# A change to a kernel

A Trainium2 kernel in raw Bass. Each change is traced through the code before it is run; then its result is given, and at the end why.

## The inputs

From the reference program:

~~~python
D_MODEL = 1024
BATCH = 1
SEQ = 512
DEPTH = 2
PLE_DIM = 256
D_FF = 2816
ROPE_THETA = 10000.0
EPS = 1e-6
NEG = -1e30
Q_BLOCK = 128
S5_WIDTH = 512
S5_GROUP = 16
S5_GROUPS = S5_WIDTH // S5_GROUP
S5_STATE = 64
NSA_HEADS = 8
NSA_KV_HEADS = 2
NSA_GQA = NSA_HEADS // NSA_KV_HEADS
NSA_HEAD_DIM = 64
CMP_LEN = 32
CMP_STRIDE = 16
SEL_BLOCK = 64
SEL_TOP = 16
WINDOW = 512
FORCE_BONUS = 1000.0
NSA_Q = NSA_HEADS * NSA_HEAD_DIM
NSA_KV = NSA_KV_HEADS * NSA_HEAD_DIM
EVEN_SIZES = (S5_WIDTH, NSA_Q, NSA_KV, NSA_KV, NSA_KV, NSA_KV, NSA_KV, NSA_KV, 3 * NSA_HEADS)
EVEN_IN = sum(EVEN_SIZES)
EVEN_MIX = S5_WIDTH + NSA_Q
MLA_HEADS = 16
MLA_LATENT = 256
MLA_ROPE = 32
MLA_V_DIM = 64
IDX_HEADS = 8
IDX_DIM = 64
DSA_TOP = 256
ODD_SIZES = (MLA_HEADS * MLA_LATENT, MLA_HEADS * MLA_ROPE, MLA_LATENT, MLA_ROPE, IDX_HEADS * IDX_DIM, IDX_DIM, IDX_HEADS)
ODD_IN = sum(ODD_SIZES)
ODD_MIX = MLA_HEADS * MLA_V_DIM
kernel_name = "hybrid_s5_nsa_dsa_macaron_trunk"
~~~

The reference program's inputs, by name, type and shape:

~~~text
x: float32 [1, 512, 1024]
p: float32 [2, 1, 512, 256]
norm_g: float32 [2, 8, 1024]
ffn1_w_in: float32 [2, 1024, 5632]
ffn1_w_out: float32 [2, 2816, 1024]
ffn2_w_in: float32 [2, 1024, 5632]
ffn2_w_out: float32 [2, 2816, 1024]
ple_w_gate: float32 [2, 1024, 1024]
ple_w_proj: float32 [2, 256, 1024]
ev_w_in: float32 [1, 1024, 1816]
ev_w_out: float32 [1, 1024, 1024]
s5_a_re: float32 [1, 32, 64]
s5_a_im: float32 [1, 32, 64]
s5_b_re: float32 [1, 32, 64, 16]
s5_b_im: float32 [1, 32, 64, 16]
s5_c_re: float32 [1, 32, 16, 64]
s5_c_im: float32 [1, 32, 16, 64]
s5_log_dt: float32 [1, 32]
s5_d: float32 [1, 512]
s5_w_glu: float32 [1, 512, 512]
nsa_pe_k: float32 [1, 32, 64]
nsa_pe_v: float32 [1, 32, 64]
nsa_wk1: float32 [1, 2048, 64]
nsa_wk2: float32 [1, 64, 64]
nsa_wv1: float32 [1, 2048, 64]
nsa_wv2: float32 [1, 64, 64]
od_w_in: float32 [1, 1024, 5480]
od_kv_norm: float32 [1, 256]
od_w_uv: float32 [1, 16, 256, 64]
od_w_out: float32 [1, 1024, 1024]
~~~

## The kernel

This version passes the check below. Parts that the changes do not touch are left out, as marked.

~~~python
from contextlib import ExitStack, contextmanager
import numpy as np
import concourse.bass as bass
from concourse import mybir
F32 = mybir.dt.float32
F32R = mybir.dt.float32r
BF16 = mybir.dt.bfloat16
ALU = mybir.AluOpType
ACT = mybir.ActivationFunctionType
AX = mybir.AxisListType
P = 128
T = 512
D = 1024
DC = D // P
FF = 2816
FC = FF // P
# ... lines 17 to 20 left out
BANKS = 4
TT = T // P
NEG = -1e30
HD = 64
STATES = 64
PAIRS = 16
# ... lines 27 to 36 left out
CMP = 31
CMP_STRIDE = 16
CMP_LEN = 32
# ... lines 40 to 44 left out
STOP = None
def plan_of(stop):
    steps = []
    for layer in range(2):
        g = 8 * layer
        steps += [("norm_in", g), ("ffn", 2 * layer), ("norm_out", g + 1, 0.5), ("mark", f"h{layer}a"),
                  ("norm_in", g + 2), ("even", 0) if layer == 0 else ("odd", 0), ("norm_out", g + 3, 1.0),
                  ("mark", f"h{layer}b"),
                  ("norm_in", g + 4), ("ffn", 2 * layer + 1), ("norm_out", g + 5, 0.5), ("mark", f"h{layer}c"),
                  ("norm_in", g + 6), ("ple", layer), ("norm_out", g + 7, 1.0), ("mark", f"h{layer}d")]
# ... lines 55 to 58 left out
    def __init__(self, engine, semaphore, start=0):
        self.engine, self.semaphore, self.n, self.local = engine, semaphore, start, 0
    def by(self, instruction, k=1):
        instruction.then_inc(self.semaphore, k)
        self.n, self.local = self.n + k, self.local + k
        return self
    def past(self, k=1):
        self.n, self.local = self.n + k, self.local + k
        return self
    def wait(self, back=0):
        self.engine.wait_ge(self.semaphore, self.n - back)
        return self
@contextmanager
def looped(engine, trips, per, unit=None, units=0, out=None, outs=0):
# ... lines 73 to 88 left out
class Feed:
# ... lines 90 to 93 left out
    def arrivals(self):
        n = 16 * (self.u // SLOTS + 1)
        return n if self.it is None else self.it * (16 * self.per // SLOTS) + n
# ... lines 97 to 104 left out
UNITS = {"ffn": 2 * FC + FO * DC, "even": 12 + 3 + 2 + DC, "odd": 12 + 2 + 2 * 16 + DC, "ple": DC + 2}
def trunk(nc, ap):
    plan = plan_of(STOP)
    n_units = sum(UNITS.get(step[0], 0) for step in plan) + (4 if STOP and STOP[-1] != "d" else 0)
    with ExitStack() as ctx:
        def sb(name, shape, dt=F32):
            return ctx.enter_context(nc.sbuf_tensor(name, shape, dt))
        def sem(name):
            return ctx.enter_context(nc.semaphore(name))
        h = sb("h", [P, DC, T])
        raw = sb("raw", [P, SLOTS, UNIT])
        w_hi = sb("w_hi", [P, SLOTS, UNIT], F32R)
        w_lo = sb("w_lo", [P, SLOTS, UNIT], F32R)
        sg = sb("sg", [P, 2, T])
        ssum = sb("ssum", [P, T])
        std = sb("std", [P, T])
        rstd = sb("rstd", [P, T])
        tmp = sb("tmp", [P, 2, T])
# ... lines 123 to 128 stand in the diff
        stat = sb("stat", [P, 3, 24])
        sq = sg
        hn_at = nc.sbuf_base
        sb("hn_region", [P, 2 * DC, T])
        arena_at = nc.sbuf_base
        ARENA = 2 * FC * T * 4
        sb("arena", [P, 2 * FC, T])
        def placed(name, offset, shape, dt=F32, base=None):
            size = 4 * int(np.prod(shape[1:])) if dt is not BF16 else 2 * int(np.prod(shape[1:]))
            assert base is not None or offset + size <= ARENA, name
            return nc.alloc_sbuf_tensor_at(name, shape, dt, offset=(arena_at if base is None else base) + offset)
        KB = 1024
        hn = (placed("hn_hi", 0, [P, DC, T], F32R, hn_at), placed("hn_lo", 16 * KB, [P, DC, T], F32R, hn_at))
        y = placed("y", 0, [P, DC, T], F32, hn_at)
        s5w = placed("s5w", 0, [P, 16, T], F32, hn_at)
        hid = (placed("hid_hi", 0, [P, FC, T], F32R), placed("hid_lo", 44 * KB, [P, FC, T], F32R))
        gate = placed("gate", 0, [P, DC, T])
        p_raw = placed("p_raw", 16 * KB, [P, 2, T])
# ... lines 147 to 149 left out
        c_all = placed("c_all", 28 * KB, [P, 4, 2, 4, P])
        z_cut = (placed("z_hi", 28 * KB, [P, 4, T], F32R), placed("z_lo", 36 * KB, [P, 4, T], F32R))
        mixed = (placed("ev_hi", 44 * KB, [P, DC, T], F32R), placed("ev_lo", 60 * KB, [P, DC, T], F32R))
        ev_rot = placed("ev_rot", 60 * KB, [P, 2, T])
        ev_turn = placed("ev_turn", 64 * KB, [P, P])
# ... lines 155 to 159 left out
        cmp_stage = small_tile("cmp_stage", [P, T])
        cmp_mask = small_tile("cmp_mask", [P, TT, P], BF16)
        row_valid = small_tile("row_valid", [P, TT])
        pe_t = small_tile("pe_t", [P, 2, CMP_LEN])
# ... lines 164 to 173 left out
        b_cur = sb("b_cur", [P, 2, P])
# ... lines 175 to 185 left out
        b_raw = b_t = s5w[:, 14:16, :]
# ... lines 187 to 198 left out
        od_rot = placed("od_rot", 56 * KB, [P, 4, T])
        od_turn = placed("od_turn", 64 * KB, [P, 2, P])
        q_idx_t = placed("q_idx", 72 * KB, [P, 4, T])
        od_work = placed("od_work", 80 * KB, [P, 4, T])
        kv_gain = sb("kv_gain", [P, 2])
        w_idx = sb("w_idx", [P, DC, IDX_HEADS])
        w_idx_cut = (sb("w_idx_hi", [P, DC, IDX_HEADS], F32R), sb("w_idx_lo", [P, DC, IDX_HEADS], F32R))
        idx_w = sb("idx_w", [P, TT - 1, IDX_HEADS])
        top8 = sb("top8", [P, 8])
        count = sb("count", [P, 2])
# ... lines 209 to 215 left out
        banks = ctx.enter_context(nc.psum_tensor("banks", [P, BANKS, T], F32))
        total = ctx.enter_context(nc.psum_tensor("total", [P, T], F32))
        xb = ctx.enter_context(nc.psum_tensor("xb", [P, 3, T], F32))
        scores = [xb[:, 0, :], xb[:, 1, :]]
# ... lines 220 to 226 stand in the diff
        unit_done = sem("unit_done")
        bank_free = sem("bank_free")
        val_raw = sem("val_raw")
        val_hi = sem("val_hi")
        val_cut = sem("val_cut")
        hid_hi_done = sem("hid_hi_done")
        hid_done = sem("hid_done")
# ... lines 234 to 242 left out
        dve_step = sem("dve_step")
# ... lines 244 to 279 left out
        EVEN_ROPED = [4, 5, 6, 7, 8, 10, 11]
        def dsa_items():
            return [(qt + 1, j, qt, 0) for j in range(4) for qt in range(TT)]
        def nsa_items():
# ... lines 284 to 296 stand in the diff
        def _(sp):
            for buf, name in CONSTS:
                sp.dma_start(buf, ap[name]).then_inc(consts_in, 16)
# ... lines 300 to 311 left out
            ups = sum(DC for s in plan if s[0] == "norm_out")
# ... lines 313 to 317 left out
        def _(pe):
            raise_first(pe, "pe")
            free, totals = Steps(pe, bank_free), Steps(pe, total_step)
            done, feed = Steps(pe, unit_done), Steps(pe, w_lo_done)
            h_squares, added = Steps(pe, h_squared), Steps(pe, y_added)
            stds, vals, hids = Steps(pe, std_done), Steps(pe, val_cut), Steps(pe, hid_done)
# ... lines 324 to 326 left out
            def passes(dst, a, b, first, last):
                for n, (s, m) in enumerate(((0, 0), (0, 1), (1, 0))):
                    ins = nc.tensor.matmul(dst, a[s], b[m], start=(first and n == 0), stop=(last and n == 2))
                return ins
            def take_unit():
                feed.past().wait()
                slot = unit.slot()
                unit.next()
                return w_hi[:, slot, :], w_lo[:, slot, :]
            def next_bank():
# ... lines 337 to 355 stand in the diff
                if totals.n:
                    stds.past().wait()
# ... lines 358 to 361 left out
            def norm_out():
                added.past(DC).wait()
# ... lines 364 to 382 stand in the diff
                    for o in range(4):
                        bank = next_bank()
                        for k in range(2):
                            ins = passes(banks[:, bank, :], cut(w, slice(None), slice(k * T + o * P, k * T + (o + 1) * P)),
                                         cut(p_cut, slice(None), k, slice(None)), k == 0, k == 1)
                    done.by(ins)
# ... lines 389 to 399 left out
            def s5_inputs():
                pe.wait_ge(dve_asks, 4)
                for c in range(2):
                    for q in range(4):
                        last = nc.tensor.transpose(xb[:, c, q * P:(q + 1) * P], b_bar[:, c, q * P:(q + 1) * P], ident[:, :])
                small.by(last)
                taken.past().wait()
            def s5_drive(j):
# ... lines 408 to 411 left out
                for c in range(2):
                    last = nc.tensor.matmul(banks[:, c, :], b_cur[rows, c, :], u_cur[rows, :], start=True, stop=True,
                                            tile_position=(32 * j, 0))
                bus.by(last)
            def s5_output(j):
# ... lines 417 to 419 left out
                for c in range(2):
                    last = nc.tensor.matmul(banks[:, 3, :], c_cur[:, c, j, :], xs[c], start=(j == 0 and c == 0),
                                            stop=(j == 3 and c == 1))
                pairs.by(last)
                if j == 3:
                    s5ys.past()
            def compress():
                pe.wait_ge(stage_in, 16 * len(EVEN_FIRST))
                for b in range(2):
                    pe.wait_ge(blk_done, b + 1)
                    for l in range(CMP_LEN):
                        last = nc.tensor.matmul(xb[:, b, 0:CMP], w1[b][:, l, :], blk[b][:, l, :],
                                                start=(l == 0), stop=(l == CMP_LEN - 1))
                    small.by(last)
# ... lines 434 to 444 left out
            def attention_item(n, items, value, probs):
                if 0 <= n - 1 < len(items):
# ... lines 447 to 450 left out
                    for b in range(w):
                        last = nc.tensor.transpose(flipped[m % 2][:, b * P:(b + 1) * P], probs[:, m % 2, b * P:(b + 1) * P],
                                                   ident[:, :])
                    flips.by(last)
# ... lines 455 to 458 left out
            def nsa_and_s5():
                items = nsa_items()
                with looped(pe, 4, {scored: 24, exped: 24, probd: 24, flips: 24, fliptaken: 24, pvs: 24,
                                    qs: 1, vals: 1, curs: 1, bus: 4, states: 4, pairs: 4, s5ys: 1}) as j:
                    qs.past().wait()
                    def score(n):
# ... lines 465 to 470 left out
                        mask = cmp_mask[:, qt, :] if br == 0 else causal_b[:, :]
                        scored.by(nc.tensor.matmul(dst[:, (w - 1) * P:w * P], ident_b[:, :], mask, start=False, stop=True))
                    def value(m):
                        w, half, qt, br = items[m]
                        cols = slice(HD * half, HD * half + HD)
                        if half == 0 and qt == 0 and br == 0:
                            vals.wait()
                        for b in range(w):
                            v = v_cmp[:, cols] if br == 0 else v_tm[:, b, (br - 1) * P + cols.start:(br - 1) * P + cols.stop]
                            last = nc.tensor.matmul(banks[cols, 2, qt * P:(qt + 1) * P], v,
                                                    s5w[:, 12 + m % 2, b * P:(b + 1) * P], start=(br == 0),
                                                    stop=(br == 2 and b == w - 1), tile_position=(0, HD * half))
                        pvs.by(last)
                    scores_of(0, items, score)
                    for n in range(len(items) + 2):
# ... lines 486 to 488 left out
                            s5_drive(n // 6)
                        if n % 6 == 1 and n > 6:
# ... lines 491 to 501 stand in the diff
                        turn(roped_chunks.index(r), turner_of(r))
                    if c in roped_chunks:
                        seen.append(c)
                all_taken()
                r = seen.pop()
# ... lines 507 to 513 stand in the diff
                    w = take_unit()
                    for t in range(TT):
                        for k in range(kn):
                            ins = passes(banks[:, tiles[t], 0:TM],
                                         cut(hn, slice(None), 3 * part + k, slice(t * P, (t + 1) * P)),
                                         cut(w, slice(None), slice(k * TM, (k + 1) * TM)),
                                         part == 0 and k == 0, part == 2 and k == kn - 1)
                    done.by(ins)
# ... lines 522 to 526 left out
                vals.past(4).wait()
                pe.wait_ge(s5_y_taken, s5ys.n)
                for _ in range(2):
                    w = take_unit()
                    for o in range(2):
                        bank = next_bank()
                        for k in range(4):
                            ins = passes(banks[:, bank, :], cut(w, slice(None), slice((2 * k + o) * P, (2 * k + o + 1) * P)),
                                         cut(z_cut, slice(None), k, slice(None)), k == 0, k == 3)
                    done.by(ins)
# ... lines 537 to 543 stand in the diff
                    for k in range(DC):
                        last = passes(xb[:, 2, 8 * t:8 * t + 8], cut(hn, slice(None), k, slice((1 + t) * P, (2 + t) * P)),
                                      cut(w_idx_cut, slice(None), k, slice(None)), k == 0, k == DC - 1)
                small.by(last)
# ... lines 548 to 561 left out
                vals.past(2).wait()
                for _ in range(2):
                    w = take_unit()
                    for t in range(TT):
                        bank = next_bank()
                        for k in range(2):
                            ins = passes(banks[:, bank, :], cut(c_cut, slice(None), k, slice(t * P, (t + 1) * P)),
                                         cut(w, slice(None), slice(k * T, (k + 1) * T)), k == 0, k == 1)
                    done.by(ins)
# ... lines 571 to 574 left out
                vals.wait()
                dense(DC, od_mixed)
            def dsa():
                items = dsa_items()
                with looped(pe, 4, {scored: 16, exped: 16, probd: 16, flips: 16, fliptaken: 16, pvs: 16,
                                    qs: 1, vals: 2, feed: 8, done: 8, free: 8}, unit, 8, out, 8) as it:
                    ws = {}
                    def project_part(j, part):
                        o, upper = part // 2, part % 2
                        if not upper:
                            ws[o] = take_unit()
# ... lines 586 to 588 left out
                        for k in range(4 * upper, 4 * upper + 4):
                            last = passes(banks[:, o, :], cut(ws[o], slice(None), slice(k * P, (k + 1) * P)),
                                          cut(hn, slice(None), k, slice(None)), k == 0, k == DC - 1)
                        if upper:
                            done.by(last)
                    def score_of(n):
                        w, j, qt, _ = items[n]
# ... lines 596 to 613 left out
                    def value(m):
                        w, j, qt, _ = items[m]
                        cols = slice(HD * (j % 2), HD * (j % 2) + HD)
                        if qt == 0 and j % 2 == 0:
                            if j:
                                pe.wait_ge(val_cut, vals.n - 1)
                            else:
                                vals.wait()
                            vals.past()
                        for b in range(w):
                            last = nc.tensor.matmul(banks[cols, 2 + j // 2, qt * P:(qt + 1) * P],
                                                    v_cur[:, b, HD * j:HD * j + HD], od_probs[:, 2 + m % 2, b * P:(b + 1) * P],
                                                    start=(b == 0), stop=(b == w - 1), tile_position=(0, HD * (j % 2)))
                        pvs.by(last)
                    for part in range(4):
                        project_part(0, part)
# ... lines 630 to 642 left out
            stages = {"norm_in": norm_in, "norm_out": norm_out, "ffn": ffn, "even": even, "odd": odd, "ple": ple}
            for step in plan:
                stages[step[0]]()
        @block.scalar
        def _(act):
            raise_first(act, "act")
            free, done = Steps(act, bank_free), Steps(act, unit_done)
# ... lines 650 to 656 left out
            def cut_unit():
                if unit.it is None and unit.u >= n_units:
# ... lines 659 to 663 left out
            def used(n=1, wait=True):
                for _ in range(n):
                    done.past().wait()
# ... lines 667 to 672 stand in the diff
                        act.wait_ge(x_in, 16 * DC)
                    else:
                        hs.past().wait()
                    if c >= 2:
                        act.wait_ge(total_step, totals.n + c - 1)
# ... lines 678 to 683 stand in the diff
            def norm_out(factor):
                totals.past().wait()
                col = 0 if factor == 1.0 else 1
                stds.by(nc.scalar.activation(std[:, :], total[:, :], ACT.Sqrt, bias=eps[:, col:col + 1],
# ... lines 688 to 693 left out
            def ffn():
                bank = out[0]
                with looped(act, FC // 2, {done: 4, free: 4, parts: 2, his: 4, hid_his: 2}, unit, 4) as it:
                    for k in range(2):
                        done.past().wait()
                        free.wait(2)
                        parts.by(nc.scalar.activation(sg[:, k, :], banks[:, (bank + 2 * k) % BANKS, :], ACT.Silu))
# ... lines 701 to 704 left out
                out[0] += 2 * FC
                with looped(act, 2, {done: 12, free: 4, y_squares: 4, added: 4, his: 12}, unit, 12) as it:
                    for k in range(4):
                        used(3)
# ... lines 709 to 721 stand in the diff
                for n in range(2):
# ... lines 723 to 729 stand in the diff
            flips, fliptaken, own = Steps(act, flip_done, 1), Steps(act, flip_taken, 1), Steps(act, act_step)
            gated, s5ys, scored = Steps(act, gates_done), Steps(act, s5_y_taken, 1), Steps(act, scores_done, 1)
            def attention_item(n, items, scale, probs, probs_t):
# ... lines 733 to 738 left out
                if 0 <= n - 1 < len(items):
                    m = n - 1
                    w = items[m][0]
                    flips.past().wait()
                    act.wait_ge(pv_done, pvs.n)
                    fliptaken.by(nc.scalar.activation(probs_t[:, m % 2, 0:w * P], flipped[m % 2][:, 0:w * P], ACT.Copy))
# ... lines 745 to 753 stand in the diff
                    if c == 1:
                        free.wait()
                        for k in range(2):
# ... lines 757 to 759 left out
                stds.by(nc.scalar.activation(std[:, :], total[:, :], ACT.Sqrt, bias=eps[:, 0:1], scale=1.0 / LATENT))
# ... lines 761 to 775 left out
                with looped(act, 4, {maxed: 16, exped: 16, flips: 16, fliptaken: 16, pvs: 16, qs: 1, own: 1,
                                     done: 8, free: 8, his: 8, raws: 2, val_his: 2}, unit, 8) as it:
                    act.wait_ge(scores_done, it * 16 + start)
                    act.wait_ge(pv_done, pvs.n)
                    own.by(nc.scalar.activation(v_cur, v_h[:, :, bass.ds(it * 256, 256)], ACT.Copy))
# ... lines 781 to 790 left out
                    free.past(8)
                out[0] += 20 + 2 * HEADS
                for c in range(DC):
# ... lines 794 to 809 stand in the diff
                out[0] += TT
                for b in range(2):
# ... lines 812 to 826 stand in the diff
                    act.wait_ge(scores_done, j * 24 + 1)
                    qs.by(nc.scalar.activation(q_cur[:, :], ev[:, j + 4, :], ACT.Copy))
                    s5ys.wait()
                    s5ys.past()
                    own.by(nc.scalar.activation(u_cur[:, :], ev[:, j, :], ACT.Copy))
                    own.by(nc.scalar.activation(b_cur[:, 0, :], b_t[:, 0, bass.ds(j * P, P)], ACT.Copy))
                    own.by(nc.scalar.activation(b_cur[:, 1, :], b_t[:, 1, bass.ds(j * P, P)], ACT.Copy))
                    own.by(nc.scalar.activation(c_cur, c_all[:, j, :, :, :], ACT.Copy))
# ... lines 835 to 854 left out
                out[0] += 4
                for c in range(DC):
                    used()
# ... lines 858 to 872 stand in the diff
                    odd()
                elif step[0] == "ple":
                    ple(step[1])
        @block.vector
        def _(dve):
            raise_first(dve, "dve")
            done, free = Steps(dve, unit_done), Steps(dve, bank_free)
            raws, vals = Steps(dve, val_raw), Steps(dve, val_cut)
            hids, hid_his = Steps(dve, hid_done), Steps(dve, hid_hi_done)
            y_squares, added = Steps(dve, y_squared), Steps(dve, y_added)
            stds, scaled, hs = Steps(dve, std_done), Steps(dve, scaled_done), Steps(dve, h_done)
            parts, own = Steps(dve, act_part), Steps(dve, dve_step)
            out = [0]
            last = [None]
            def did(instruction, steps=own, k=1):
                steps.by(instruction, k)
                last[0] = steps
            def settle():
                last[0].wait()
            def looped_dve(trips, per, tail):
                settle()
                last[0] = tail
# ... lines 895 to 900 left out
            def norm_in(g):
                root()
                for c in range(DC):
                    if c >= 2:
                        dve.wait_ge(val_cut, vals.n + c - 1)
                    did(nc.vector.scalar_tensor_tensor(tmp[:, c % 2, :], h[:, c, :], gains[:, g, c:c + 1], rstd[:, :],
                                                       ALU.mult, ALU.mult), raws)
                vals.past(DC)
# ... lines 909 to 919 left out
            def plain(c, bank):
                did(nc.vector.tensor_copy(y[:, c, :], banks[:, bank, :]), free)
# ... lines 922 to 928 left out
            def ffn():
                bank = out[0]
                with looped_dve(FC // 2, {done: 4, free: 4, parts: 2, hids: 2, hid_his: 2}, hids) as it:
                    for k in range(2):
                        done.past(2).wait()
                        parts.past().wait()
                        settle()
                        did(nc.vector.tensor_tensor(tmp[:, k, :], sg[:, k, :],
                                                    banks[:, (bank + 2 * k + 1) % BANKS, :], ALU.mult), free, 2)
                        hid_his.past().wait()
                        settle()
                        did(nc.vector.tensor_tensor(hid[1][:, it * 2 + k, :], tmp[:, k, :],
                                                    hid[0][:, it * 2 + k, :].bitcast(F32), ALU.subtract), hids)
                out[0] += 2 * FC
                clear_sum()
                with looped_dve(2, {done: 12, free: 4, y_squares: 4, added: 4}, added) as it:
                    for k in range(4):
                        done.past(3).wait()
                        take_y(it * 4 + k)
                out[0] += 4
            def ple():
                for c in range(DC):
                    done.past().wait()
# ... lines 952 to 956 left out
                for c in range(DC):
                    if c % 4 == 0:
                        done.past().wait()
# ... lines 960 to 973 left out
            def ts(dst, a, s1, s2, op0, op1=None, steps=own):
                settle()
                if op1 is None:
# ... lines 977 to 979 left out
            def rope_start(k, bank):
                settle()
                did(nc.vector.tensor_copy(tmp[:, k % 2, :], banks[:, bank, :]), free)
# ... lines 983 to 991 left out
            def s5_scalars():
# ... lines 993 to 1041 left out
                tt(v(19), v(14), a_im, ALU.mult)
                tt(v(18), v(18), v(19), ALU.subtract)
                tt(v(18), v(18), v(16), ALU.mult)
# ... lines 1045 to 1051 stand in the diff
                tt(m(zs[0]), m(bi), col(17), ALU.mult)
                tt(m(zs[1]), m(br), col(18), ALU.mult)
                tt(b_bar[:, 1, :], zs[0], zs[1], ALU.add, asks)
# ... lines 1055 to 1060 left out
            def s5_part(q, j, part):
# ... lines 1062 to 1073 left out
                if part == 0:
# ... lines 1075 to 1081 left out
                elif part == 1:
                    doublings(range(7, POW))
                elif part == 2:
# ... lines 1085 to 1092 left out
                elif part == 3:
# ... lines 1094 to 1097 left out
                elif part == 4:
# ... lines 1099 to 1108 left out
            def s5_end(q):
                pairs.wait()
                settle()
                did(nc.vector.tensor_copy(s5_d[:, 4:5], s5_d[:, bass.ds(q, 1)]))
                settle()
# ... lines 1114 to 1119 stand in the diff
                    for a in range(2):
                        part = src[:, CMP_STRIDE * a:CMP_STRIDE * (a + CMP)].rearrange("p (c l) -> p l c", l=CMP_STRIDE)
                        pe_ = pe_t[:, b, CMP_STRIDE * a:CMP_STRIDE * (a + 1)].rearrange(
                            "p (l o) -> p l o", o=1).to_broadcast([P, CMP_STRIDE, CMP])
                        tt(blk[b][:, CMP_STRIDE * a:CMP_STRIDE * (a + 1), :], part, pe_, ALU.add, own if a == 0 else blks)
# ... lines 1125 to 1160 left out
            def nsa_and_s5():
                for qt in range(TT):
                    g3 = gates[:, qt, :].rearrange("p (h b) -> p h b", b=3)[:, :, 0]
                    ts(g3, g3, row_valid[:, qt:qt + 1], None, ALU.mult)
                items = nsa_items()
                with looped_dve(4, {scored: 24, maxed: 24, exped: 24, probd: 24, own: 48 + OWN_S5, pvs: 24, raws: 1,
                                    vals: 1, curs: 1, bus: 4, states: 4, pairs: 4, s5ys: 1}, raws) as j:
# ... lines 1168 to 1177 left out
                    vals.wait()
                    did(nc.vector.tensor_copy(tmp[:, 0, :], banks[:, 2, :]), raws)
                    vals.past()
            def index():
# ... lines 1182 to 1189 left out
                for t in range(TT - 1):
# ... lines 1191 to 1206 left out
                    for _ in range(ROUNDS - 1):
# ... lines 1208 to 1226 left out
            def odd():
                dests = c_kv + [k_rope, k_idx] + q_idx + [q_rope[:, c, :] for c in range(4)]
                project(ODD_ROPED, dests, lambda c: (od_rot[:, 2, :], od_rot[:, 3, :]) if c in NARROW else
                        (od_rot[:, 0, :], od_rot[:, 1, :]))
                index()
                for half in range(2):
                    done.past().wait()
# ... lines 1234 to 1239 left out
                with looped_dve(4, {scored: 16, maxed: 16, exped: 16, probd: 16, own: 32, pvs: 16, raws: 2, vals: 2,
                                    done: 8, free: 8}, raws) as it:
                    def query(j, o):
                        done.past().wait()
# ... lines 1244 to 1247 left out
                    for n in range(len(items) + 1):
# ... lines 1249 to 1251 left out
                        if n in (10, 16):
                            pvs.past(8).wait()
                            vals.wait()
# ... lines 1255 to 1257 left out
                            vals.past()
                out[0] += 2 * HEADS
                clear_sum()
                for c in range(DC):
                    done.past().wait()
                    take_y(c)
# ... lines 1264 to 1271 stand in the diff
                for c in range(12):
                    done.past().wait()
                    bank = (out[0] + c) % BANKS
                    if c in roped_chunks:
                        rope_start(roped_chunks.index(c), bank)
                    else:
                        settle()
                        did(nc.vector.tensor_copy(dests[c], banks[:, bank, :]), free)
                    if waiting:
                        end()
                    if c in roped_chunks:
# ... lines 1283 to 1285 left out
            def even():
                dests = [ev[:, c, :] for c in range(4)] + q_t + [kc_t, vc_t, ks_t, kw_t]
                project(EVEN_ROPED, dests, lambda c: (ev_rot[:, 0, :], ev_rot[:, 1, :]))
                done.past(3).wait()
# ... lines 1290 to 1304 left out
                vals.past(4)
                for c in range(4):
                    if c % 2 == 0:
                        done.past()
                    small.past().wait()
                    if c >= 2:
                        dve.wait_ge(val_cut, vals.n + c - 1)
# ... lines 1312 to 1315 left out
                vals.past(4)
                out[0] += 4
                clear_sum()
                for c in range(DC):
                    done.past().wait()
                    take_y(c)
            did(nc.vector.memset(eps[:, 0:1], EPS))
            did(nc.vector.memset(eps[:, 1:2], 4 * EPS))
# ... lines 1324 to 1328 left out
            for step in plan:
                if step[0] == "norm_in":
                    norm_in(step[1])
                elif step[0] == "norm_out":
                    norm_out(step[1])
                elif step[0] == "ffn":
                    ffn()
                elif step[0] == "even":
                    even()
                elif step[0] == "odd":
                    odd()
                elif step[0] == "odd":
# ... lines 1341 to 1344 left out
        def _(pool):
            scaled, hs = Steps(pool, scaled_done), Steps(pool, h_done)
            his, los = Steps(pool, w_hi_done), Steps(pool, w_lo_done)
            val_his, vals = Steps(pool, val_hi), Steps(pool, val_cut)
# ... lines 1349 to 1370 left out
            def ffn():
# ... lines 1372 to 1375 left out
            def ple():
# ... lines 1377 to 1380 left out
            def even():
# ... lines 1382 to 1391 left out
            def odd():
# ... lines 1393 to 1409 left out
def tables():
# ... lines 1411 to 1420 left out
    cos64, sin64, turn64 = rotary(HD)
    cos32, sin32, turn32 = rotary(32)
# ... lines 1423 to 1425 left out
    last = at * CMP_STRIDE + CMP_LEN - 1
# ... lines 1427 to 1433 left out
def lay(inputs):
# ... lines 1435 to 1464 left out
    s5_b = np.zeros((2, STATES, 2, PAIRS, 2, 16), np.float32)
    s5_c = np.zeros((4, 2, STATES, 2, 4, 8, 16), np.float32)
    for c, part in enumerate(("re", "im")):
# ... lines 1468 to 1477 left out
    even = [blocks(np.concatenate([ev[:, 0:512], q_cols, ev[:, 1024:1408], ev[:, 1536:1664]], axis=1), P),
            rows(np.concatenate([ev[:, 1408:1536], ev[:, 1664:1792], ev[:, 1792:1816]], axis=1), 3, TM),
            blocks(inputs["s5_w_glu"][0], 2 * P), blocks(np.concatenate([ev_out[0:512], nsa_rows]), P)]
    odd = [blocks(odd_in, P), blocks(inputs["od_w_uv"][0].transpose(1, 0, 2).reshape(2 * P, D), T),
           blocks(od[:, 0:4096], P), blocks(inputs["od_w_out"][0], P)]
    units = []
    for layer, mixer in enumerate((even, odd)):
# ... lines 1485 to 1512 left out
~~~

## The check

Each version is built for the chip and then run in the instruction-level simulator with its race detector on. The run must end, and the outputs must be finite and agree with the reference within bounds. A version can fail by a data race, a semaphore race, a deadlock, NaN or inf, wrong values, a read of memory that it has not written, or a refusal by the build. The simulator fills memory that was never written with NaN and refuses most reads of bytes that still belong to an earlier tile.

## Change 1, to the kernel above

~~~diff
--- before.py
+++ after.py
@@ -123,6 +123,7 @@
         gains = sb("gains", [P, 16, DC])
         ones = sb("ones", [P, P])
         eps = sb("eps", [P, 2])
+        warmed = sb("warmed", [P, 1])
         ident = sb("ident", [P, P])
         ident_b = sb("ident_b", [P, P], BF16)
         causal_b = sb("causal_b", [P, P], BF16)
@@ -220,7 +221,10 @@
         flipped = [xb[:, 2, :], total[:, :]]
         consts_in = sem("consts_in")
         x_in = sem("x_in")
+        rotary_in = sem("rotary_in")
         stage_in = sem("stage_in")
+        s5_in = sem("s5_in")
+        p_in = sem("p_in")
         raw_in = [sem(f"raw_in{s}") for s in range(SLOTS)]
         w_hi_done = sem("w_hi_done")
         w_lo_done = sem("w_lo_done")
@@ -284,13 +288,12 @@
             return [((1, qt + 1, qt + 1)[br], half, qt, br) for half in range(2) for qt in range(TT) for br in range(3)]
         CONSTS = [(gains[:, :, :], "gains"), (ident[:, :], "ident"), (sg[:, 0, 0:P], "causal"),
                   (kv_gain[:, :], "kv_gain"), (w_idx[:, :, :], "w_idx")]
-        EVEN_FIRST = [(ev_rot[:, 0, :], "cos64"), (ev_rot[:, 1, :], "sin64"), (ev_turn[:, :], "turn64"),
-                      (cmp_stage[:, :], "cmp_mask"), (row_valid[:, :], "row_valid"), (pe_t[:, :, :], "pe_t"),
+        EVEN_ROTARY = [(ev_rot[:, 0, :], "cos64"), (ev_rot[:, 1, :], "sin64"), (ev_turn[:, :], "turn64")]
+        EVEN_FIRST = [(cmp_stage[:, :], "cmp_mask"), (row_valid[:, :], "row_valid"), (pe_t[:, :, :], "pe_t"),
                       (w2[:, :, :], "w2"), (s5_prm[:, :, :], "s5_prm"), (s5_d[:, 0:4], "s5_d"),
                       (w1[0][:, :, :], "w1_k"), (w1[1][:, :, :], "w1_v")]
-        ODD_FIRST = [(od_rot[:, 0, :], "cos64"), (od_rot[:, 1, :], "sin64"), (od_rot[:, 2, :], "cos32"),
-                     (od_rot[:, 3, :], "sin32"), (od_turn[:, 0, :], "turn64"), (od_turn[:, 1, :], "turn32")]
-        BETWEEN = ["s5_b", "s5_c", "p_t"]
+        ODD_ROTARY = [(od_rot[:, 0, :], "cos64"), (od_rot[:, 1, :], "sin64"), (od_rot[:, 2, :], "cos32"),
+                      (od_rot[:, 3, :], "sin32"), (od_turn[:, 0, :], "turn64"), (od_turn[:, 1, :], "turn32")]
         def cut(pair, *index):
             return pair[0][index], pair[1][index]
         @block.sync
@@ -337,19 +340,21 @@
                 free.past().wait()
                 out[0] += 1
                 return (out[0] - 1) % BANKS
-            def columns(w, x, k0=0, kn=DC, bank=None, first=True, last=True):
+            def columns(w, x, k0=0, kn=DC, bank=None, first=True, last=True, cut_before=None):
                 if bank is None:
                     bank = next_bank()
                 for k in range(kn):
+                    if cut_before is not None:
+                        pe.wait_ge(val_cut, cut_before + k + 1)
                     ins = passes(banks[:, bank, :], cut(w, slice(None), slice(k * P, (k + 1) * P)),
                                  cut(x, slice(None), k0 + k, slice(None)), first and k == 0, last and k == kn - 1)
                 return ins, bank
             def looped_units(trips, per, outs, steps):
                 assert outs % BANKS == 0
                 return looped(pe, trips, {feed: per, done: per, free: outs, **steps}, unit, per, out, outs)
-            def dense(n, x):
-                for _ in range(n):
-                    done.by(columns(take_unit(), x)[0])
+            def dense(n, x, cut_before=None):
+                for i in range(n):
+                    done.by(columns(take_unit(), x, cut_before=cut_before if i == 0 else None)[0])
             def all_taken():
                 pe.wait_ge(bank_free, free.n + BANKS)
             def norm_in():
@@ -364,19 +369,22 @@
                 stds.past().wait()
                 totals.by(nc.tensor.matmul(total[:, :], ones[:, :], ssum[:, :], start=True, stop=True))
             def ffn():
-                vals.past(DC).wait()
+                before = vals.n
+                vals.past(DC)
                 with looped_units(FC // 2, 4, 4, {}):
-                    dense(4, hn)
-                hids.past(FC).wait()
+                    dense(4, hn, before)
+                before = hids.n
+                hids.past(FC)
                 with looped_units(2, 12, 4, {}):
                     for _ in range(4):
                         bank = None
                         for part, kn in enumerate((8, 8, 6)):
+                            pe.wait_ge(hid_done, before + 8 * part + kn)
                             ins, bank = columns(take_unit(), hid, 8 * part, kn, bank, part == 0, part == 2)
                             done.by(ins)
             def ple():
-                vals.past(DC).wait()
-                dense(DC, hn)
+                vals.past(DC)
+                dense(DC, hn, vals.n - DC)
                 vals.past(2).wait()
                 for _ in range(2):
                     w = take_unit()
@@ -491,11 +499,12 @@
                             s5_output(n // 6 - 1)
                     vals.past()
             def project(roped_chunks, turner_of):
-                pe.wait_ge(stage_in, 16 * len(EVEN_FIRST) if roped_chunks is EVEN_ROPED else
-                           16 * len(EVEN_FIRST + BETWEEN + ODD_FIRST))
                 seen = []
                 for c in range(12):
-                    dense(1, hn)
+                    dense(1, hn, vals.n - DC if c == 0 else None)
+                    if c == roped_chunks[0]:
+                        pe.wait_ge(rotary_in, 16 * len(EVEN_ROTARY if roped_chunks is EVEN_ROPED else
+                                                       EVEN_ROTARY + ODD_ROTARY))
                     if seen:
                         pe.wait_ge(bank_free, free.n - 1 + BANKS)
                         r = seen.pop()
@@ -507,7 +516,7 @@
                 turn(roped_chunks.index(r), turner_of(r))
                 ropes.past(len(roped_chunks))
             def even():
-                vals.past(DC).wait()
+                vals.past(DC)
                 project(EVEN_ROPED, lambda c: ev_turn[:, :])
                 tiles = [next_bank() for _ in range(TT)]
                 for part, kn in enumerate((3, 3, 2)):
@@ -537,7 +546,7 @@
                 vals.past(4).wait()
                 dense(DC, mixed)
             def odd():
-                vals.past(DC).wait()
+                vals.past(DC)
                 project(ODD_ROPED, lambda c: od_turn[:, 1 if c in NARROW else 0, :])
                 vals.past().wait()
                 for t in range(TT - 1):
@@ -667,6 +676,9 @@
                     cut_unit()
             def cut_value(dst, src):
                 val_his.by(nc.scalar.activation(dst, src, ACT.Copy))
+            def warm(func):
+                own.wait()
+                own.by(nc.scalar.activation(warmed[:, :], eps[:, 0:1], func))
             def norm_in():
                 for c in range(DC):
                     if h_squares.n < DC:
@@ -678,6 +690,7 @@
                     h_squares.by(nc.scalar.activation(sq[:, c % 2, :], h[:, c, :], ACT.Square))
                 totals.past(DC).wait()
                 stds.by(nc.scalar.activation(std[:, :], total[:, :], ACT.Sqrt, bias=eps[:, 0:1], scale=1.0 / D))
+            def cut_hn():
                 for c in range(DC):
                     raws.past().wait()
                     cut_value(hn[0][:, c, :], tmp[:, c % 2, :])
@@ -709,13 +722,11 @@
                         square_y(it * 4 + k)
                 out[0] += 4
             def ple(layer):
-                act.dma_start(p_raw[:, :, :], ap["p_t"][layer, :, :, :]).then_inc(stage_in, 16)
                 for c in range(DC):
                     used()
                     free.past().wait()
                     parts.by(nc.scalar.activation(gate[:, c, :], gate[:, c, :], ACT.Sigmoid))
-                stage[0] += 16
-                act.wait_ge(stage_in, stage[0])
+                act.wait_ge(p_in, 16 * (layer + 1))
                 for c in range(2):
                     cut_value(p_cut[0][:, c, :], p_raw[:, c, :])
                 out[0] += DC
@@ -723,7 +734,14 @@
                     used()
                     for o in range(4):
                         square_y(4 * n + o)
-            stage = [0]
+            def bring(kind, layer):
+                if kind == "ple":
+                    act.dma_start(p_raw[:, :, :], ap["p_t"][layer, :, :, :]).then_inc(p_in, 16)
+                for buf, name in {"even": EVEN_ROTARY, "odd": ODD_ROTARY}.get(kind, []):
+                    act.dma_start(buf, ap[name]).then_inc(rotary_in, 16)
+                if kind == "even":
+                    for buf, name in EVEN_FIRST:
+                        act.dma_start(buf, ap[name]).then_inc(stage_in, 16)
             small, asks = Steps(act, small_act), Steps(act, dve_asks)
             curs, pairs, qs, pvs = Steps(act, cur_done), Steps(act, pair_used, 1), Steps(act, q_done), Steps(act, pv_done, 1)
             maxed, exped, probd = Steps(act, max_done), Steps(act, exp_done, 1), Steps(act, probs_done)
@@ -745,9 +763,6 @@
                     if m >= 1:
                         pvs.past()
             def odd():
-                for buf, name in ODD_FIRST:
-                    act.dma_start(buf, ap[name]).then_inc(stage_in, 16)
-                stage[0] += 16 * len(ODD_FIRST)
                 for c in range(12):
                     used()
                     free.past()
@@ -794,16 +809,12 @@
                     used()
                     square_y(c)
             def even():
-                for buf, name in EVEN_FIRST:
-                    act.dma_start(buf, ap[name]).then_inc(stage_in, 16)
-                stage[0] += 16 * len(EVEN_FIRST)
                 for c in range(12):
                     used()
                     free.past()
                 out[0] += 12
                 used(3)
-                act.dma_start(b_raw, ap["s5_b"]).then_inc(stage_in, 16)
-                stage[0] += 16
+                act.dma_start(b_raw, ap["s5_b"]).then_inc(s5_in, 16)
                 for t in range(TT):
                     gated.by(nc.scalar.activation(gates[:, t, :], banks[:, (out[0] + t) % BANKS, 2 * P:TM], ACT.Sigmoid))
                     free.past()
@@ -812,15 +823,14 @@
                     asks.past().wait()
                     small.by(nc.scalar.activation(cmp_h[:, 2, 0:CMP], cmp_h[:, 1, 0:CMP], ACT.Sigmoid, scale=GELU))
                 act.wait_ge(small_taken, 6)
-                act.dma_start(c_all[:, :, :, :, :], ap["s5_c"]).then_inc(stage_in, 16)
-                stage[0] += 16
+                act.dma_start(c_all[:, :, :, :, :], ap["s5_c"]).then_inc(s5_in, 16)
                 small.by(nc.scalar.activation(s5_v[:, 0, :], s5_prm[:, 2, :], ACT.Exp))
                 asks.past().wait()
                 own.by(nc.scalar.activation(s5_v[:, 3, :], s5_v[:, 1, :], ACT.Exp))
                 own.by(nc.scalar.activation(s5_v[:, 6, :], s5_v[:, 4, :], ACT.Sin))
                 small.by(nc.scalar.activation(s5_v[:, 7, :], s5_v[:, 5, :], ACT.Sin))
                 asks.past(2).wait()
-                act.wait_ge(stage_in, stage[0])
+                act.wait_ge(s5_in, 32)
                 items = nsa_items()
                 with looped(act, 4, {maxed: 24, exped: 24, flips: 24, fliptaken: 24, pvs: 24, qs: 1,
                                      curs: 1, own: 4, s5ys: 1, raws: 1, val_his: 1}) as j:
@@ -858,15 +868,22 @@
                     square_y(c)
             act.wait_ge(bank_free, BANKS)
             act.wait_ge(masks_done, 1)
+            own.by(nc.scalar.activation(warmed[:, :], eps[:, 0:1], ACT.Sqrt))
             for _ in range(SLOTS):
                 cut_unit()
-            for step in plan:
+            for n, step in enumerate(plan):
                 if step[0] == "norm_in":
                     norm_in()
+                    if plan[n + 1][0] == "ffn":
+                        warm(ACT.Silu)
+                    cut_hn()
                 elif step[0] == "norm_out":
+                    warm(ACT.Sqrt)
                     norm_out(step[2])
                 elif step[0] == "ffn":
                     ffn()
+                    if n + 3 < len(plan):
+                        bring(*plan[n + 3][0:2])
                 elif step[0] == "even":
                     even()
                 elif step[0] == "odd":
@@ -1045,7 +1062,7 @@
                 col = lambda k: s5_v[:, k, :].rearrange("p (t o) -> p t o", o=1).to_broadcast([P, PAIRS, 32])
                 m = lambda a: a.rearrange("p (t n) -> p t n", n=32)
                 br, bi = b_raw[:, 0, :], b_raw[:, 1, :]
-                dve.wait_ge(stage_in, 16 * len(EVEN_FIRST) + 32)
+                dve.wait_ge(s5_in, 32)
                 tt(m(zs[0]), m(br), col(17), ALU.mult)
                 tt(m(zs[1]), m(bi), col(18), ALU.mult)
                 tt(b_bar[:, 0, :], zs[0], zs[1], ALU.subtract)
@@ -1114,6 +1131,7 @@
                 did(nc.vector.scalar_tensor_tensor(ev[:, q, :], u_cur[:, :], s5_d[:, 4:5], banks[:, 3, :], ALU.mult,
                                                    ALU.add), s5ys)
             def compress():
+                dve.wait_ge(stage_in, 16 * len(EVEN_FIRST))
                 settle()
                 did(nc.vector.tensor_copy(cmp_mask[:, :, :].rearrange("p t n -> p (t n)"), cmp_stage[:, :]))
                 for b, src in enumerate((kc_t, vc_t)):
@@ -1264,8 +1282,8 @@
             def project(roped_chunks, dests, rotary_of):
                 waiting = []
                 vals.wait()
-                dve.wait_ge(stage_in, 16 * len(EVEN_FIRST) if roped_chunks is EVEN_ROPED else
-                            16 * len(EVEN_FIRST + BETWEEN + ODD_FIRST))
+                dve.wait_ge(rotary_in, 16 * len(EVEN_ROTARY if roped_chunks is EVEN_ROPED else
+                                                EVEN_ROTARY + ODD_ROTARY))
                 def end():
                     c = waiting.pop()
                     rope_end(roped_chunks.index(c), dests[c], *rotary_of(c))
~~~

### Trace

1. The hunks in order.
 - `warmed` [P,1] is added in SBUF.
 - Semaphores `rotary_in`, `s5_in` and `p_in` are added.
 - The staging lists split into `EVEN_ROTARY` (3), `EVEN_FIRST` (8) and `ODD_ROTARY` (6).
 - PE: `columns` and `dense` gain `cut_before`, the `hid` wait is split by part, and `ffn`, `ple`, `even` and `odd` lose their whole `val_cut` wait. `project` moves its rotary wait.
 - ACT: `warm` and `cut_hn` are added, and staging DMAs move into `bring` after `ffn`. `s5_b` and `s5_c` use `s5_in`; the step loop changes.
 - DVE: the s5 scalars wait on `s5_in`, `compress` on `stage_in`, and `project` on `rotary_in`.

2. Does `plan[n + 3]` name the right mixer, given the "mark" entries? PE runs `stages[step[0]]()` with no "mark" key, so the returned plan cannot hold marks. Without them the first steps are norm_in 0, ffn 1, norm_out 2, norm_in 3, even 4. Then 1+3=4 is even, 7+3=10 is ple 0, 13+3=16 is odd, and 19+3=22 is ple 1. Each tuple has two items for `bring(kind, layer)`. For norm_in, `plan[n + 1]` exists in this plan.

3. Does `bring` overwrite `hid`? `hid` covers arena bytes 0 to 88 KiB. `ev_rot` is at 60 to 64 KiB, `ev_turn` at 64, `p_raw` at 16 to 20, `od_rot` at 56 to 64 and `od_turn` at 64. ACT's second ffn loop runs `used(3)` for eight outputs and `used` waits `done` per unit. After the last, all 24 phase-2 units are done, each increment attached to a matmul. The Trainium skill's TensorE page says matmuls complete in program order, so no read of `hid` remains. DVE's `hid` accesses precede `hid_done`, which PE waited on. The DMA writes are ordered behind both.

4. Is anything staged into bytes used by the following norm_out and norm_in? Those use `y`, `hn`, `sg`, `tmp`, `std`, `rstd`, `ssum` and `h`. The printed targets lie in the arena, apart from `hn_region`. The placements of `w1`, `w2`, `s5_prm` and the `small_tile` function are left out. They were formerly loaded when ACT entered `even`, while PE could still read `hn`, so a place in `hn` would have raced already. No printed line shows a conflict for the rest.

5. Do the semaphore totals match?
 - `rotary_in` gets 3×16=48, then 6×16=96, giving 144. PE and DVE wait 48 for even and 144 for odd, each the full total.
 - Could odd's increments meet the 48 wait? They are issued after ffn 13, whose `done` counts follow PE's even work, and DVE's pass is behind PE's bank waits there.
 - `stage_in` gets 8×16=128; PE and DVE `compress` wait 128.
 - `s5_in` gets 32, and both waits are 32.
 - `p_in`: ple 0 waits 16 and ple 1 waits 32. The second DMA is issued after ACT passed the first wait.
 No partial count of DMAs in flight together on one semaphore is trusted.

6. Is every staged tensor still read after its wait? On PE, the rotary wait follows `dense` of chunk 4, the first of `EVEN_ROPED`. `turn` for it comes only with chunk 5. `ODD_ROPED` is left out; its first entry plays the same part. On DVE, `project` waits at its top before `rope_end`. `compress` waits before `cmp_stage` and `pe_t`, and PE's `compress` waits before `w1`. ACT's read of `s5_prm` follows `asks` and `small_taken` 6, which follow `compress` through DVE. The DVE call order in lines 1290 to 1304 is left out; ACT's printed sequence puts the two compress requests before the s5 ones.

7. The split `val_cut` wait. On entry `before = vals.n`; for k=0 the wait is before+1, for k=3 before+4, for k=7 before+8. DVE's own rule, `vals.n + c - 1` for reusing `tmp[c % 2]`, also counts one increment per chunk: at c=2 it waits n+1. Pool raises it after the low half, which follows ACT's high half, so both halves of chunk k are there. Do later units lack the wait? Unit 0 of each `dense` passed all eight first. In the ffn loop the constant is absolute and already met on trips 2 to 11. In `project`, c=0 uses `vals.n - DC` directly after `past(DC)`. In `ple` the base is the same, and the test `is not None` accepts base 0.

8. Does the later wait expose `tmp` or `sg`? DVE writes `tmp[:, k, :]` in ffn after `done.past(2).wait()`; unit 0 done means all eight chunks were cut, so Pool has finished reading `tmp`. ACT's `sg` write also follows `done`. In `even` and `odd`, DVE runs `vals.wait()` before `rope_start`. Closed by those waits.

9. The split `hid_done` wait. Part 0 needs 0+8=8, part 1 needs 8+8=16, part 2 needs 16+6=22, equal to FC. The chunks read are 0 to 7, 8 to 15 and 16 to 21. DVE adds 2 per trip in chunk order over 11 trips. PE now opens phase-2 banks while DVE may be in phase 1, but `next_bank` still runs `free.past().wait()`, and DVE frees each pair only after its last read. So no bank is overwritten or collided with. `y` over `hn`: DVE's first `take_y` needs three phase-2 units, so all phase-1 reads of `hn` are complete. Cycle? ACT and DVE in phase 1 need only units PE has already issued in order, and slot recycling still follows `done`.

10. `warm`: the activation reads `eps[:, 0:1]` and writes `warmed`, both SBUF [P,1], legal for ScalarE. The first write is before the loop; later ones run `own.wait()`, which orders the write after write. `own` gains counts; does another engine rely on `act_step`? Printed lines use it only on ACT through `Steps`. Is `eps` written in time? ACT waits `bank_free` BANKS and `masks_done` 1 first; DVE's memsets open its program, ahead of lines 1324 to 1328, left out, where the initial counts would come. This is the one early read resting partly on unseen lines. Between `stds.by` and `cut_hn` the warm op needs only earlier ACT work, so it cannot hang.

11. Build side: `warmed` is 4 bytes per partition and three semaphores are few against the 256 on the core, of which some are reserved. `stage` has no printed use left, nor have `BETWEEN` and `ODD_FIRST`. `bring` and `warm` are called after `own` and the lists exist.

12. Forecast: no fault is found. The riskiest new access is the staging DMA into `hid` bytes directly after ffn, closed by the last `used(3)`. Next is PE's chunkwise read of `hn` and `hid`, closed by the absolute counts. The residue is the unseen `eps` ordering and hidden placements. The version is expected to pass.

Verdict before the run: it passes the check (chance of passing: 83 in 100).

### Result

The version passed the check.

## Why change 1 passed

A near version failed with a data race:

~~~text
RaceCondition: Single-core race (core 0)
READ(cmp_stage_69) without proper synchronization with prior op WRITE(cmp_stage_69) that updates stage_in to 16, but this READ only waited on stage_in >= 0. The prior op is SDMA packets on HWDGE queue of Activation (qActDynamicHW) engines 0,1,2,3,4,5,6,7,8,9,10,11,12,13,14,15 (#3 on engine 0).
Prior Instruction I-5429 : ACT DMACopy out=[dt.float32@cmp_stage_69_set:[[512, 128], [1, 512]]] in=[dt.float32@in_cmp_mask_set:[[512, 128], [1, 512]]] queue=qActDynamicHW mode=Copy oob_is_err=True cce_op=AluOpType.bypass single_packet=False ant_dge_precooked=True  update:S[stage_in]+=16
[cut]
~~~

From that version to this one (the hunks that bear on the fault; 6 others are left out):

~~~diff
--- before.py
+++ after.py
@@ -816,6 +815,5 @@
                 out[0] += 12
                 used(3)
-                act.dma_start(b_raw, ap["s5_b"]).then_inc(stage_in, 16)
-                stage[0] += 16
+                act.dma_start(b_raw, ap["s5_b"]).then_inc(s5_in, 16)
                 for t in range(TT):
                     gated.by(nc.scalar.activation(gates[:, t, :], banks[:, (out[0] + t) % BANKS, 2 * P:TM], ACT.Sigmoid))
@@ -1066,5 +1063,5 @@
                 m = lambda a: a.rearrange("p (t n) -> p t n", n=32)
                 br, bi = b_raw[:, 0, :], b_raw[:, 1, :]
-                dve.wait_ge(stage_in, 16 * len(EVEN_FIRST) + 32)
+                dve.wait_ge(s5_in, 32)
                 tt(m(zs[0]), m(br), col(17), ALU.mult)
                 tt(m(zs[1]), m(bi), col(18), ALU.mult)
@@ -1135,4 +1132,5 @@
                                                    ALU.add), s5ys)
             def compress():
+                dve.wait_ge(stage_in, 16 * len(EVEN_FIRST))
                 settle()
                 did(nc.vector.tensor_copy(cmp_mask[:, :, :].rearrange("p t n -> p (t n)"), cmp_stage[:, :]))
~~~

The new schedule issues the eight `EVEN_FIRST` loads earlier on the ACT queue, right after `ffn` instead of at the head of ACT's `even`, and the old wait at the head of DVE's `project` becomes a wait on `rotary_in`, which covers only the three rotary loads. DVE's first read of a staged buffer from the other list is the `tensor_copy` from `cmp_stage` in `compress`. There `dve.wait_ge(stage_in, 16 * len(EVEN_FIRST))` waits for 8 × 16 = 128, every increment of that semaphore.

The near version lacked that line. Its message names the pair: the DMA write of `cmp_stage` that brings `stage_in` to 16, and a read that "only waited on stage_in >= 0". Its later DVE wait, 128 + 32 = 160 before the `b_raw` reads, did not cover `compress`.

The separate `s5_in` makes 128 mean what it says. Were `s5_b` still counted on `stage_in`, its partial increments could fill the count while an earlier load was unfinished. The deciding rule, that a read needs proper synchronization with the prior write, here a wait on `stage_in` reaching the writer's count, comes from the message. That, of DMAs in flight together on one semaphore, only the full count proves landing comes from the DMA skill page.

On a chip. No chip run of this version is shown, and a pass in the simulator leaves that open.

The trace in hindsight. The forecast was right. Step 6 decided it with "`compress` waits before `cmp_stage` and `pe_t`", backed by step 5's totals: 48 and 144 on `rotary_in`, 128 on `stage_in`, 32 on `s5_in`, 16 then 32 on `p_in`. Step 4 rested on left-out placements, step 7 on Pool's left-out increments, step 6 on the left-out DVE call order, and step 10 partly on left-out start counts. The pass settles these doubts for the simulator only.

To carry over. When a staging semaphore is split and a shared early wait is narrowed, list each engine's first read of every staged buffer and check that a wait for the full count on that buffer's own semaphore precedes it.
